# Attention and depthwise convolution block followed by a product-key expert layer

A Trainium2 kernel in Tile, and a series of changes to it. Each change is traced through the code, then its result is given.

The first stage normalises and transposes the input, projects it with three-term hi/lo matmuls, applies rotary scaling, and queues the 31-tap convolution steps in `ct_v` and `ct_p`. The second stage runs 64 attention units, one head of one 128-row tile each, and fits side work into named slots: `slot` resumes one generator at a time, taking waiting output projections from `pend` first and convolution work from `convq` otherwise. Attention and convolution projections are both added into `X`, and the later stages score product keys, pick the top 16, and add gathered or dense expert rows to `X` before a final normalisation. Buffers are slots of tagged pools, and a tile's first write waits for a free slot of its tag. Dependencies between engines are tracked from the tiles each instruction reads and writes.

## The inputs

The reference program's inputs, by name, type and shape:

~~~text
x: float32 [1, 1024, 1024]
norm1_g: float32 [1024]
w_in: float32 [1024, 1792]
q_norm_g: float32 [64]
k_norm_g: float32 [64]
conv_dw: float32 [31, 1, 512]
conv_b: float32 [512]
conv_ln_g: float32 [512]
conv_ln_b: float32 [512]
w_out: float32 [1024, 1024]
norm2_g: float32 [1024]
peer_wq: float32 [1024, 2048]
peer_keys: float32 [2, 128, 128]
peer_u: float32 [16384, 1024]
peer_v: float32 [16384, 1024]
final_g: float32 [1024]
~~~

## The kernel

This version passes the check below. Parts that the changes do not touch are left out, as marked.

~~~python
from contextlib import ExitStack
import numpy as np
import concourse.bass as bass
import concourse.tile as tile
from concourse import mybir
import concourse._compat as _compat
def _warn_once_fixed(msg, *args, **kwargs):
    kwargs.pop("level", None)
_compat.warn_once_per_call_stack = _warn_once_fixed
_compat.log.warn_once_per_call_stack = _warn_once_fixed
try:
    import concourse.bass as _b
    _b.log.warn_once_per_call_stack = _warn_once_fixed
except Exception:
    pass
F32 = mybir.dt.float32
F32R = mybir.dt.float32r
BF = mybir.dt.bfloat16
I32 = mybir.dt.int32
U32 = mybir.dt.uint32
AF = mybir.ActivationFunctionType
ALU = mybir.AluOpType
AX = mybir.AxisListType
PSUM = bass.MemoryType.PSUM
RIGHT = "right"
DRAM = bass.MemoryType.DRAM
P = 128
D = 1024
T = 1024
NT = T // P
DC = D // P
NH = 8
HD = 64
CW = 31
PAD = (CW - 1) // 2
NCT = 4
PH = 8
NK = 128
KK = 16
EPS = 1e-6
NEG = -3.4028234663852886e38
NB = [KK // (a + 1) for a in range(KK)]
NCAND = sum(NB)
NG = 3
TB = 32
GCH = 4
NPERS = 4
K0 = 40
WIN = 2
NVI = 5
KW = 3.5
KB = 1.6
MAN = True
NROW = 5
PGAT = 0
RB = 4
NACT = 0
RH = 4
CP1 = 4
CP2 = 3
CV2 = 2
def peer_block(tc, I, out, dbg=None):
    nc = tc.nc
    ctx = ExitStack()
    V, A, G, PE, SY = nc.vector, nc.scalar, nc.gpsimd, nc.tensor, nc.sync
    def f(ap):
        return ap.bitcast(F32)
    def bc(ap, n, axis):
        s = list(ap.shape)
        return ap.unsqueeze(axis).to_broadcast(s[:axis] + [n] + s[axis:])
    def row(name):
        a = I[name]
        return bass.AP(tensor=a.tensor, offset=a.offset, ap=[[0, P], [1, a.shape[-1]]])
    def chain(*gens):
        for g_ in gens:
            yield from g_
    const = ctx.enter_context(tc.tile_pool(name="const", bufs=1))
    small = ctx.enter_context(tc.tile_pool(name="small", bufs=4))
    dram = ctx.enter_context(tc.tile_pool(name="dram", bufs=1, space=DRAM))
    ident = const.tile([P, P], F32, name="ident")
    SY.dma_start(ident[:], I["ident"])
    ones = const.tile([P, P], F32, name="ones")
    V.memset(ones[:], 1.0)
    mhalf = const.tile([P, 16], F32, name="mhalf")
    V.memset(mhalf[:], -0.5)
    def rpow(dst, src, n, scale):
        m = small.tile([P, 16], F32, name="rp")
        G.tensor_scalar(m[:, :n], src, scale, EPS, op0=ALU.mult, op1=ALU.add)
        G.tensor_tensor(dst, m[:, :n], mhalf[:, :n], op=ALU.pow)
    def rms_scale(src, junk):
        ss = small.tile([P, 1], F32, name="ss")
        A.activation(junk, src, AF.Square, accum_out=ss[:])
        rs = small.tile([P, 1], F32, name="rs")
        rpow(rs[:], ss[:], 1, 1.0 / D)
        return rs
    def split(hi, lo, src, hi_eng=A, lo_eng=V):
        if hi_eng is A:
            A.copy(hi, src)
        else:
            hi_eng.tensor_copy(hi, src)
        lo_eng.tensor_tensor(lo, src, f(hi), op=ALU.subtract)
    def mm3(ps, ah, al, bh, bl, start, stop):
        PE.matmul(ps, ah, bh, start=start, stop=False)
        PE.matmul(ps, ah, bl, start=False, stop=False)
        PE.matmul(ps, al, bh, start=False, stop=stop)
    with ExitStack() as fr:
        qk = fr.enter_context(tc.tile_pool(name="qk", bufs=1))
        Q = qk.tile([P, NT, NH * HD], F32, name="Q")
        KP = qk.tile([P, 2, T], F32R, name="KP")
        VV = qk.tile([P, NT, 2 * HD], F32, name="VV")
        cw = qk.tile([P, NCT, CW], F32, name="cw")
        cvec = qk.tile([P, 3, NCT], F32, name="cvec")
        y = [qk.tile([P, T], F32, name=f"y{c}") for c in range(NCT)]
        cv = fr.enter_context(tc.tile_pool(name="cv", bufs=4))
        cm_ = fr.enter_context(tc.tile_pool(name="cm", bufs=1))
        hp = [None] * NCT
        def taps_v(c):
            V.tensor_scalar(y[c][:], hp[c][:, 0:T], cw[:, c, 0:1], cvec[:, 0, c:c + 1], op0=ALU.mult, op1=ALU.add)
            yield
            for w in range(1, CW):
                V.scalar_tensor_tensor(y[c][:], hp[c][:, w:w + T], cw[:, c, w:w + 1], y[c][:],
                                       op0=ALU.mult, op1=ALU.add)
                yield
        def taps_p(c):
            A.activation(y[c][:], hp[c][:, 0:T], AF.Identity, bias=cvec[:, 0, c:c + 1], scale=cw[:, c, 0:1])
            yield
            for w in range(1, CW):
                for o in (0, 512):
                    m = cm_.tile([P, 512], F32, name="cm", tag="cm", bufs=2)
# ... lines 130 to 132 left out
        class Steps:
            def __init__(self):
                self.q = []
            def add(self, gen):
                self.q.append(gen)
            def adv(self, n):
                while n > 0 and self.q:
                    if next(self.q[0], "end") == "end":
                        self.q.pop(0)
                    else:
                        n -= 1
        ct_v, ct_p = Steps(), Steps()
        with ExitStack() as st:
            a_ = st.enter_context(tc.tile_pool(name="A", bufs=1))
            ps = st.enter_context(tc.tile_pool(name="psA", bufs=2, space=PSUM))
            st.enter_context(tc.manual_schedule())
            g1 = a_.tile([P, D], F32, name="g1", tag="wqkv", bufs=8)
            gq = a_.tile([P, 4, HD], F32, name="gq")
            HT = [[a_.tile([P, 4, 512], F32R, name=f"HT{p}_{i}") for i in range(4)] for p in range(2)]
            raws = {}
            def hT(p, dc, t0, n):
                th, o = divmod(t0, 512)
                return HT[p][th * 2 + dc // 4][:, dc % 4, o:o + n]
            def load(key):
                r = a_.tile([P, D], F32, name="h", tag="h", bufs=RH)
                if key[0] == "x":
                    SY.dma_start(r[:], I["x"][key[1] * P:(key[1] + 1) * P, :])
                elif key[0] == "ag":
                    SY.dma_start(r[:].rearrange("p (c n) -> p c n", c=DC), I["w_ag"][key[1]])
                else:
# ... lines 163 to 166 left out
            order += [("q", j) for j in range(DC)]
            ol = dict(i=0)
            def more(n=1):
                for _ in range(n):
                    if ol["i"] < len(order):
                        load(order[ol["i"]])
                        ol["i"] += 1
            def prep_a(t):
                h = raws[("x", t)]
                jk = a_.tile([P, D], BF, name="jk", tag="jk", bufs=2)
                rs = rms_scale(h[:], jk[:])
                V.scalar_tensor_tensor(h[:], h[:], rs[:], g1[:], op0=ALU.mult, op1=ALU.mult)
            def prep_b(t):
                h = raws.pop(("x", t))
                th, o = divmod(t * P, 512)
                for q4 in range(2):
                    pt = ps.tile([P, 4, P], F32, name="ptA", tag="t", bufs=4)
                    for j in range(4):
                        dc = q4 * 4 + j
                        PE.transpose(pt[:, j, :], h[:, dc * P:(dc + 1) * P], ident[:])
                    split(HT[0][th * 2 + q4][:, :, o:o + P], HT[1][th * 2 + q4][:, :, o:o + P], pt[:])
                more()
            WAG, WQ, PA = {}, {}, {}
            def wsplit_ag(b, lo_eng=V):
                raw = raws.pop(("ag", b))
                hl = [a_.tile([P, DC, P], F32R, name="wag", tag="wqkv", bufs=8) for _ in range(2)]
                split(hl[0][:], hl[1][:], raw[:].rearrange("p (c n) -> p c n", c=DC), lo_eng=lo_eng)
                WAG[b] = hl
                more()
            def wsplit_q(j, lo_eng):
                if j % 2 == 0:
                    WQ[j // 2] = [a_.tile([P, 2, 768], F32R, name=f"wq{p}{j}", tag="wqkv", bufs=8) for p in range(2)]
                hl = WQ[j // 2]
                raw = raws.pop(("q", j))
                split(hl[0][:, j % 2, :], hl[1][:, j % 2, :], raw[:, :768], lo_eng=lo_eng)
                more()
            def ag_mm(c, th, k):
                if k == 1:
                    PA[c, th] = ps.tile([P, 2, 512], F32, name="pa", tag="big", bufs=2)
                w = WAG[k * NCT + c]
                for dc in range(DC):
                    mm3(PA[c, th][:, k, :], w[0][:, dc, :], w[1][:, dc, :],
                        hT(0, dc, th * 512, 512), hT(1, dc, th * 512, 512), dc == 0, dc == DC - 1)
            def ag_sg(c, th):
                sg = a_.tile([P, 512], F32, name="sg", tag="jk", bufs=2)
                A.activation(sg[:], PA[c, th][:, 1, :], AF.Sigmoid)
                PA[c, th] = (PA[c, th], sg)
            def ag_mul(c, th):
                pa, sg = PA.pop((c, th))
                if th == 0:
                    hp[c] = cv.tile([P, T + 2 * PAD], F32, name=f"hp{c}", tag="hp")
                    V.memset(hp[c][:, :PAD], 0.0)
                    V.memset(hp[c][:, PAD + T:], 0.0)
                V.tensor_tensor(hp[c][:, PAD + th * 512:PAD + (th + 1) * 512], pa[:, 0, :], sg[:], op=ALU.mult)
            PK, PQ, NQ, KR = {}, {}, {}, {}
            def kv_mm(t, dcs=range(DC)):
                if dcs[0] == 0:
                    PK[t] = ps.tile([P, 512], F32, name="pkv", tag="t", bufs=4)
                for dc in dcs:
                    for s3 in range(3):
                        PE.matmul(PK[t][:, :256], hT((0, 0, 1)[s3], dc, t * P, P), WQ[dc // 2][(0, 1, 0)[s3]][:, dc % 2, 512:768],
                                  start=dc == 0 and s3 == 0, stop=dc == DC - 1 and s3 == 2)
            def q_mm(t, dcs=range(DC)):
                if dcs[0] == 0:
                    PQ[t] = ps.tile([P, 2, 512], F32, name="pq", tag="big", bufs=2)
                for dc in dcs:
                    for s3 in range(3):
                        PE.matmul(PQ[t][:, 0, :], hT((0, 0, 1)[s3], dc, t * P, P), WQ[dc // 2][(0, 1, 0)[s3]][:, dc % 2, 0:512],
                                  start=dc == 0 and s3 == 0, stop=dc == DC - 1 and s3 == 2)
            RP = {}
            def rope_ld(t):
                r = a_.tile([P, 4, HD], F32, name="rope", tag="rope", bufs=2)
                SY.dma_start(r[:, 0:2, :], I["rope"][t])
                RP[t] = r
            def rope_w(t):
                r = RP[t]
                for cs in range(2):
                    G.tensor_tensor(r[:, 2 + cs, :], r[:, cs, :], gq[:, 2 + cs, :], op=ALU.mult)
                for cs in range(2):
                    G.tensor_tensor(r[:, cs, :], r[:, cs, :], gq[:, cs, :], op=ALU.mult)
            def norm1(t, src, nh, tag):
                sq = a_.tile([P, nh * HD], F32, name="sq", tag=tag, bufs=RH if tag == "h" else 3)
                A.activation(sq[:], src, AF.Square)
                ss = small.tile([P, 10], F32, name="ss10")
                V.tensor_reduce(ss[:, :nh], sq[:].rearrange("p (h d) -> p h d", d=HD), axis=AX.X, op=ALU.add)
                rs10 = small.tile([P, 10], F32, name="rs10")
                rpow(rs10[:, :nh], ss[:, :nh], nh, 1.0 / HD)
                NQ[t, nh] = rs10
            def norm2(t, src, nh, tag, cs, dst):
                rs10 = NQ.pop((t, nh))
                rope = RP[t]
                n = a_.tile([P, nh, HD], F32, name="h", tag=tag, bufs=RH if tag == "h" else 3)
                V.tensor_tensor(n[:], src.rearrange("p (h d) -> p h d", d=HD), bc(rs10[:, :nh], HD, 2), op=ALU.mult)
                t2 = a_.tile([P, nh, HD], F32, name="t2", tag=tag, bufs=RH if tag == "h" else 3)
                for half in range(2):
                    o = t2[:].rearrange("p h (a b c) -> p h a b c", a=2, b=2)[:, :, :, half, :]
                    i0 = n[:].rearrange("p h (a b c) -> p h a b c", a=2, b=2)[:, :, :, 1 - half, :]
                    i1 = rope[:, cs + 1, :].rearrange("p (a b c) -> p a b c", a=2, b=2)[:, :, half, :]
                    V.tensor_tensor(o, i0, bc(i1, nh, 1), op=ALU.mult)
                G.tensor_tensor(n[:], n[:], bc(rope[:, cs, :], nh, 1), op=ALU.mult)
                G.tensor_tensor(dst, n[:], t2[:], op=ALU.add)
            def k1(t):
                norm1(t, PK[t][:, 0:128], 2, "nk")
                A.copy(VV[:, t, :], PK[t][:, 128:256])
            def k2(t):
                kr = a_.tile([P, 2, HD], F32, name="kr", tag="kr", bufs=2)
                norm2(t, PK.pop(t)[:, 0:128], 2, "nk", 2, kr[:])
                KR[t] = kr
            def k3(t):
                kr = KR.pop(t)
                kd = a_.tile([P, 2, 2, HD], F32, name="kd", tag="kd", bufs=1)
                V.tensor_copy(kd[:], bc(kr[:], 2, 2))
                pk = ps.tile([P, 4, P], F32, name="pk", tag="t", bufs=4)
                for kv in range(2):
                    PE.transpose(pk[:, kv, :], kd[:, kv].rearrange("p a b -> p (a b)"), ident[:])
                dst = KP[:, :, t * P:(t + 1) * P]
                A.copy(dst, pk[:, 0:2, :])
                V.tensor_tensor(dst[HD:], pk[HD:, 0:2, :], f(dst[HD:]), op=ALU.subtract)
            def q1(t):
                norm1(t, PQ[t][:, 0, :], 8, "h")
            def q2(t):
                norm2(t, PQ.pop(t)[:, 0, :], 8, "h", 0, Q[:, t, :].rearrange("p (h d) -> p h d", d=HD))
                RP.pop(t)
            more(2)
# ... lines 291 to 332 left out
            for ci_, c in enumerate(seq):
                nb_ = [4 + seq[ci_ + 1], seq[ci_ + 1]] if ci_ < 2 else []
                for th in range(2):
                    for k in (1, 0):
# ... lines 337 to 347 left out
                        if k == 0:
                            ag_sg(c, th)
                            ct_v.adv(1)
                            ag_mul(c, th)
                            ct_v.adv(2)
                        else:
                            ct_v.adv(3)
                        ct_p.adv(CP1)
                WAG.pop(c), WAG.pop(c + 4)
                (ct_p if ci_ == 0 else ct_v).add((taps_p if ci_ == 0 else taps_v)(c))
            lo4, hi4 = range(0, 4), range(4, 8)
            rope_ld(0)
            rope_ld(1)
            for t in (0, 1):
                kv_mm(t, lo4)
                q_mm(t, lo4)
            for j in range(4, 8):
                wsplit_q(j, V if j % 2 == 0 else G)
            for t in (0, 1):
                kv_mm(t, hi4)
                q_mm(t, hi4)
            def tile_ew(t):
                rope_w(t)
                k1(t)
                q1(t)
                k2(t)
                ct_v.adv(CV2)
                q2(t)
                ct_p.adv(CP2)
                if t + 2 < NT:
                    rope_ld(t + 2)
            tile_ew(0)
            for t in range(2, NT):
                if t < 6:
                    kv_mm(t)
                    k3(t - 2)
                    q_mm(t)
                    tile_ew(t - 1)
                elif t == 6:
                    kv_mm(6)
                    k3(4)
                    tile_ew(5)
                    kv_mm(7)
                    k3(5)
                    q_mm(6)
                    rope_w(6)
                    k1(6)
                    k2(6)
                    rope_w(7)
                    k1(7)
                    k2(7)
                    k3(6)
                else:
                    q1(6)
                    q_mm(7)
                    k3(7)
                    q2(6)
                    ct_v.adv(2)
                    q1(7)
                    q2(7)
        if dbg is not None and "Q" in dbg:
            SY.dma_start(dbg["Q"], Q[:])
            SY.dma_start(dbg["KP"], f(KP[:]))
# ... lines 411 to 413 left out
        xp = ctx.enter_context(tc.tile_pool(name="xp", bufs=1, side=RIGHT))
        X = xp.tile([P, NT, D], F32, name="X")
        with ExitStack() as st:
            b_ = st.enter_context(tc.tile_pool(name="B", bufs=1))
            ps = st.enter_context(tc.tile_pool(name="psB", bufs=1, space=PSUM))
            st.enter_context(tc.manual_schedule())
            def side_bank(name):
                return ps.tile([P, 512], F32, name=name, tag="x", bufs=1)
            def layernorm_steps():
                avg = b_.tile([P, P], F32, name="avg")
                V.memset(avg[:], 1.0 / 512)
                vv = small.tile([P, NT], F32, name="vv")
                for th in range(2):
                    s_ = slice(th * 512, th * 512 + 512)
                    yield "p"
                    pm = side_bank("pm")
                    for c in range(NCT):
                        PE.matmul(pm[:], avg[:], y[c][:, s_], start=c == 0, stop=c == NCT - 1)
                    sqs = []
                    for c in range(NCT):
                        yield "c" if c % 2 == 0 else "q"
                        V.tensor_tensor(y[c][:, s_], y[c][:, s_], pm[:], op=ALU.subtract)
                        q_ = b_.tile([P, 512], F32, name="csq", tag="csq", bufs=4)
                        A.activation(q_[:], y[c][:, s_], AF.Square)
                        sqs.append(q_)
                    yield "p"
                    pv = side_bank("pv")
                    for t4 in range(4):
                        for c in range(NCT):
                            PE.matmul(pv[:, 2 * t4:2 * t4 + 2], sqs[c][:, t4 * P:(t4 + 1) * P], ones[:, 0:2],
                                      start=c == 0, stop=c == NCT - 1)
                    yield "c"
                    V.tensor_copy(vv[:, th * 4:th * 4 + 4], pv[:, 0:8].rearrange("p (a b) -> p a b", b=2)[:, :, 0])
                rv = small.tile([P, NT], F32, name="rv")
                rpow(rv[:], vv[:], NT, 1.0 / 512)
                for th in range(2):
                    s_ = slice(th * 512, th * 512 + 512)
                    yield "c"
                    dgs = []
                    for t4 in range(4):
                        dg = b_.tile([P, P], F32, name="dg", tag="dg", bufs=4)
                        V.tensor_scalar(dg[:], ident[:], rv[:, th * 4 + t4:th * 4 + t4 + 1], None, op0=ALU.mult)
                        dgs.append(dg)
                    yield "p"
                    pr = side_bank("pr")
                    for t4 in range(4):
                        PE.matmul(pr[:, t4 * P:(t4 + 1) * P], ones[:], dgs[t4][:], start=True, stop=True)
                    for c in range(NCT):
                        yield "c" if c % 2 == 0 else "q"
                        V.tensor_tensor(y[c][:, s_], y[c][:, s_], pr[:], op=ALU.mult)
                for th in range(2):
                    s_ = slice(th * 512, th * 512 + 512)
                    yield "c"
                    for c in range(NCT):
                        A.activation(y[c][:, s_], y[c][:, s_], AF.Silu, bias=cvec[:, 2, c:c + 1], scale=cvec[:, 1, c:c + 1])
            WO = {}
            def wo_load(c):
                raw = b_.tile([P, D], F32, name="woraw", tag="woraw", bufs=2)
                SY.dma_start(raw[:], I["w_out"][c])
                WO[c] = raw
            def wo_split(c, pool, tag, bufs, lo_eng=G):
                hl = [pool.tile([P, D], F32R, name=f"wo{c}{p}", tag=tag, bufs=bufs) for p in range(2)]
                split(hl[0][:], hl[1][:], WO[c][:], lo_eng=lo_eng)
                WO[c] = hl
            def outproj(t, src):
                mT = [b_.tile([P, 4, P], F32R, name=f"mT{p}", tag=f"mT{p}", bufs=2) for p in range(2)]
                if src is None:
                    c0 = 4
                    for c in range(NCT):
                        if c % 2 == 0:
                            yield "q"
                        split(mT[0][:, c, :], mT[1][:, c, :], y[c][:, t * P:(t + 1) * P])
                else:
                    c0 = 0
                    yield "p"
                    pt = ps.tile([P, 4, P], F32, name="pmT", tag="x", bufs=1)
                    for j in range(4):
                        PE.transpose(pt[:, j, :], src[:, j * P:(j + 1) * P], ident[:])
                    yield "c"
                    split(mT[0][:], mT[1][:], pt[:])
                for n0 in (0, 512):
                    yield "p"
                    po = side_bank("pwo")
                    for c in range(4):
                        mm3(po[:], mT[0][:, c, :], mT[1][:, c, :], WO[c0 + c][0][:, n0:n0 + 512], WO[c0 + c][1][:, n0:n0 + 512],
                            c == 0, c == 3)
                    yield "c"
                    V.tensor_tensor(X[:, t, n0:n0 + 512], X[:, t, n0:n0 + 512], po[:], op=ALU.add)
            def wo_conv():
                yield "q"
                wo_load(6)
                wo_load(7)
                yield "q"
                wo_split(6, cv, "hp", 4)
                yield "q"
                wo_split(7, cv, "hp", 4)
            units = [(t, h) for t in range(NT) for h in range(NH)]
            NU = len(units)
            QD, qT, Pm_, PT_, sums_, po_, S_ = {}, {}, {}, {}, {}, {}, {}
            pend = []
            convq = []
            side = dict(gen=None, need=None, started=False)
            def slot(s):
                if side["gen"] is None:
                    if not pend and not convq:
                        return
                    side["gen"] = (pend or convq).pop(0)
                    side["need"] = next(side["gen"])
                if side["need"] == s:
                    side["need"] = next(side["gen"], None)
                    if side["need"] is None:
                        side["gen"] = None
            def qd_copy(g):
                t, h = units[4 * g]
                qd = b_.tile([P, 4, 2, HD], F32, name="qd", tag="qd", bufs=2)
                A.copy(qd[:], bc(Q[:, t, h * HD:(h + 4) * HD].rearrange("p (h d) -> p h d", d=HD), 2, 2))
                QD[g] = qd
            def qt_make(g):
                qd = QD.pop(g)
                pt = ps.tile([P, 4, P], F32, name="ptq", tag="pt", bufs=2)
                for j in range(4):
                    PE.transpose(pt[:, j, :], qd[:, j].rearrange("p a b -> p (a b)"), ident[:])
                qh = b_.tile([P, 4, P], F32R, name="qh", tag="qh", bufs=2)
                ql = b_.tile([P, 4, P], F32R, name="ql", tag="ql", bufs=2)
                split(qh[:], ql[:], pt[:])
                qT[g] = (qh, ql)
            def s_mm(u):
# ... lines 541 to 543 left out
                S = ps.tile([P, T], F32, name="S", tag="S", bufs=2)
                for n0 in (0, 512):
                    PE.matmul(S[:, n0:n0 + 512], qh[:, h % 4, :], KP[:, kv, n0:n0 + 512], start=True, stop=False)
                    PE.matmul(S[:, n0:n0 + 512], ql[:, h % 4, :], KP[:, kv, n0:n0 + 512], start=False, stop=True)
                S_[u] = S
            def s_exp(u):
                t, h = units[u]
                S = S_.pop(u)
                if h == 0:
                    sums_[t] = small.tile([P, NH], F32, name="sums")
                mx = small.tile([P, 1], F32, name="mx")
                V.tensor_reduce(mx[:], S[:], axis=AX.X, op=ALU.max, negate=True)
                Pm = b_.tile([P, T], F32, name="Pm", tag="Pm", bufs=2)
                A.activation(Pm[:], S[:], AF.Exp, bias=mx[:], accum_out=sums_[t][:, h:h + 1])
                Pm_[u] = Pm
            def p_tr(u):
                Pm = Pm_.pop(u)
                PT = b_.tile([P, NT, P], F32, name="PT", tag="PT", bufs=2)
                for q4 in range(2):
                    pt = ps.tile([P, 4, P], F32, name="ptP", tag="pt", bufs=2)
# ... lines 564 to 570 left out
            def pv(u):
                t, h = units[u]
                kv = h // (NH // 2)
                PT = PT_.pop(u)
                if h == 0:
                    po_[t] = ps.tile([P, NH * HD], F32, name="po", tag="po", bufs=1)
# ... lines 577 to 580 left out
                if h == NH - 1:
                    rz = small.tile([P, NH], F32, name="rz")
                    V.reciprocal(rz[:], sums_[t][:])
                    mo = b_.tile([P, NH, HD], F32, name="mo", tag="mo", bufs=2)
# ... lines 585 to 598 left out
            for u in range(NU + 1):
# ... lines 600 to 602 left out
                g = (u + 4) // 4
                if u % 4 == 0 and 4 * g < NU:
                    qd_copy(g)
                if u + 2 < NU:
                    s_mm(u + 2)
                if u % 4 == 1 and 4 * g < NU and (u + 3) // 4 == g:
                    qt_make(g)
                slot("p")
# ... lines 611 to 618 left out
                ct_v.adv(1)
                if u % 2 == 0:
                    ct_p.adv(1)
                if not ct_v.q and not ct_p.q and not side["started"]:
                    side["started"] = True
                    convq += [layernorm_steps(), wo_conv()] + [outproj(t, None) for t in range(NT)]
                slot("q")
            while side["gen"] is not None or pend or convq:
                for s in "cpq":
                    slot(s)
            if dbg is not None and "y" in dbg:
                for c in range(NCT):
                    SY.dma_start(dbg["y"][c], y[c][:])
    if dbg is not None and "x2" in dbg:
        SY.dma_start(dbg["x2"].rearrange("(t p) d -> p t d", p=P), X[:])
    if dbg is not None and dbg.get("stop") == "front":
        for t in range(NT):
            SY.dma_start(out[t * P:(t + 1) * P, :], X[:, t, :])
        ctx.close()
        return
    ND = NT - NG
    TD = ND * P
    SD = dram.tile([NT, P, 2 * PH, NK], F32, name="SD")
    GD = dram.tile([max(TD // TB, 1), P, NK, TB], F32, name="GD")
    HDm = dram.tile([K0, P, TD], F32, name="HDm")
    HND = dram.tile([max(NG, 1), P, D], F32, name="HND")
    gp = ctx.enter_context(tc.tile_pool(name="gp", bufs=1))
    h_ = ExitStack()
    hp_ = h_.enter_context(tc.tile_pool(name="hnp", bufs=1))
    HN = [hp_.tile([P, DC, TD], F32R, name=f"HN{p}") for p in range(2)]
    u_ = ExitStack()
    tk = u_.enter_context(tc.tile_pool(name="tk", bufs=1))
    up = u_.enter_context(tc.tile_pool(name="up", bufs=1))
    psu = u_.enter_context(tc.tile_pool(name="psU", bufs=1, space=PSUM))
    ge, gg = {}, {}
    iota = tk.tile([P, NK], F32, name="iota")
    SY.dma_start(iota[:], I["iota"])
    keys = up.tile([P, 2, NK], F32, name="keys")
    SY.dma_start(keys[:], I["keysT"])
    HG = [up.tile([P, DC, NG * P], F32R, name=f"HG{p}") for p in range(2)] if NG else None
    def hnorm(t, wp, g2):
        h = wp.tile([P, D], F32, name="hn", tag="hn", bufs=2)
# ... lines 661 to 667 left out
        for q4 in range(2):
            pt = psu.tile([P, 4, P], F32, name="ptH", tag="g", bufs=2)
# ... lines 670 to 672 left out
    with tc.tile_pool(name="wp", bufs=1) as wp:
        g2 = wp.tile([P, D], F32, name="g2")
# ... lines 675 to 677 left out
    gb = u_.enter_context(tc.tile_pool(name="gb", bufs=1))
# ... lines 679 to 682 left out
    def wload(b):
        if b < len(blocks):
            raw = up.tile([P, DC, P], F32, name="wqr", tag="raw", bufs=2)
            SY.dma_start(raw[:], I["peer_wq"][blocks[b][1]])
            wst["raw", b] = raw
    def wsplit(b):
        if b < len(blocks):
            hi = up.tile([P, DC, P], F32R, name="wqh", tag="uh", bufs=2)
            lo = up.tile([P, DC, P], F32R, name="wql", tag="ul", bufs=2)
            split(hi[:], lo[:], wst.pop(("raw", b))[:], lo_eng=G)
            wst["w", b] = (hi, lo)
    def wmat(b):
        (src, o, t0, n), blk = blocks[b]
        N = n * P
        hi, lo = wst.pop(("w", b))
        pq = psu.tile([P, 2, 512], F32, name="pqT", tag="h", bufs=2)
        for dc in range(DC):
            mm3(pq[:, 0, :N], hi[:, dc, :], lo[:, dc, :], src[0][:, dc, o * P:o * P + N],
                src[1][:, dc, o * P:o * P + N], dc == 0, dc == DC - 1)
        wst["pq", b] = pq
    def wevac(b):
        if 0 <= b < len(blocks):
            N = blocks[b][0][3] * P
            qt = up.tile([P, 512], F32, name="qt", tag="qt", bufs=2)
            A.copy(qt[:, :N], wst.pop(("pq", b))[:, 0, :N])
            wst["qt", b] = qt
    def wscore(b):
        if 0 <= b < len(blocks):
            (src, o, t0, n), blk = blocks[b]
            qt = wst.pop(("qt", b))
            sp = psu.tile([P, 4, NK], F32, name="sp", tag="s", bufs=2)
            for j in range(n):
                PE.matmul(sp[:, j, :], qt[:, j * P:(j + 1) * P], keys[:, blk % 2, :], start=True, stop=True)
            wst["sp", b] = sp
    def wstore(b):
        if 0 <= b < len(blocks):
            (src, o, t0, n), blk = blocks[b]
            so = up.tile([P, 4, NK], F32, name="so", tag="so", bufs=1)
            A.copy(so[:, :n, :], wst.pop(("sp", b))[:, :n, :])
            A.dma_start(SD[t0:t0 + n, :, blk, :].rearrange("t p n -> p t n"), so[:, :n, :])
    def top16(src, n, vals, idx):
        V.max(vals[:, 0:8], src)
        V.max_index(idx[:, 0:8], vals[:, 0:8], src)
        r = tk.tile([P, NK], F32, name="mr", tag="mr", bufs=2)
        V.match_replace(r[:, :n], vals[:, 0:8], src, NEG)
        V.max(vals[:, 8:16], r[:, :n])
        V.max_index(idx[:, 8:16], vals[:, 8:16], r[:, :n])
    TT, VI, SS = {}, {}, {}
    def sload(t, hd):
        s_ = tk.tile([P, 2, NK], F32, name="s", tag="s", bufs=3)
        SY.dma_start(s_[:], SD[t, :, 2 * hd:2 * hd + 2, :])
        SS[t, hd] = s_
    def topk1(t, hd):
        if hd == 0:
            VI[t] = (tk.tile([P, 2, PH, KK], F32, name="v12", tag="v12", bufs=NVI),
                     tk.tile([P, 2, PH, KK], U32, name="ix", tag="ix", bufs=NVI))
        v, ix = VI[t]
        s_ = SS.pop((t, hd))
        for half in range(2):
            top16(s_[:, half, :], NK, v[:, half, hd, :], ix[:, half, hd, :])
    def topk2(t):
        v, ix = VI.pop(t)
        xf = tk.tile([P, 2, PH, KK], F32, name="xf", tag="xf", bufs=1)
        V.tensor_copy(xf[:], ix[:])
        V.tensor_scalar(xf[:, 0], xf[:, 0], float(NK), None, op0=ALU.mult)
        cs = tk.tile([P, PH, NCAND], F32, name="cs", tag="cs", bufs=1)
        ci = tk.tile([P, PH, NCAND], F32, name="ci", tag="ci", bufs=1)
# ... lines 750 to 762 left out
        tv = tk.tile([P, PH, KK], F32, name="tv", tag="tv", bufs=1)
        pi = tk.tile([P, PH, KK], U32, name="pi", tag="pi", bufs=1)
# ... lines 765 to 768 left out
        pf = tk.tile([P, PH, KK], F32, name="pf", tag="pf", bufs=1)
        V.tensor_copy(pf[:], pi[:])
        d = tk.tile([P, PH, KK], F32, name="d", tag="d", bufs=1)
        V.tensor_tensor(d[:], tv[:], tv[:, :, 0:1].to_broadcast([P, PH, KK]), op=ALU.subtract)
        A.activation(d[:], d[:], AF.Exp)
        e = tk.tile([P, PH, KK], F32, name="e", tag="e", bufs=1)
        eqs = {}
        def diff(hd):
            if hd < PH:
                eqs[hd] = tk.tile([P, KK, NCAND], F32, name="eq", tag="eq", bufs=2)
                io = iota[:, :NCAND].unsqueeze(1).to_broadcast([P, KK, NCAND])
                G.tensor_tensor(eqs[hd][:], bc(pf[:, hd, :], NCAND, 2), io, op=ALU.subtract)
# ... lines 781 to 789 left out
        z = small.tile([P, PH], F32, name="z")
        V.tensor_reduce(z[:], d[:], axis=AX.X, op=ALU.add)
        rz = small.tile([P, PH], F32, name="rz2")
        V.reciprocal(rz[:], z[:])
        pool = gp if t < NG else tk
        g = pool.tile([P, PH * KK], F32, name=f"g{t}" if t < NG else "g", **({} if t < NG else dict(tag="g", bufs=1)))
        V.tensor_tensor(g[:].rearrange("p (h k) -> p h k", h=PH), d[:], bc(rz[:], KK, 2), op=ALU.mult)
        ei = pool.tile([P, PH * KK], I32, name=f"ei{t}" if t < NG else "ei", **({} if t < NG else dict(tag="ei", bufs=1)))
# ... lines 798 to 804 left out
        else:
            ii = tk.tile([P, 2, PH * KK], I32, name="ii", tag="ii", bufs=1)
            V.tensor_single_scalar(ii[:, 0, :], ei[:], 7, op=ALU.logical_shift_right)
            V.tensor_single_scalar(ii[:, 1, :], ei[:], NK - 1, op=ALU.bitwise_and)
            fi = tk.tile([P, 2, PH * KK], F32, name="fi", tag="fi", bufs=1)
            V.tensor_copy(fi[:], ii[:])
            pt = psu.tile([P, 3, P], F32, name="ptT", tag="s", bufs=2)
            for j, a in enumerate((fi[:, 0, :], fi[:, 1, :], g[:])):
                PE.transpose(pt[:, j, :], a, ident[:])
            tr = tk.tile([P, 3, P], F32, name="tr", tag="tr", bufs=3)
# ... lines 815 to 818 left out
    def gprep(g):
        t, q = NG + g // 32, g % 32
        tr = TT[t]
        o1 = gb.tile([P, 4, NK], F32, name="o1", tag="o1", bufs=2)
        o2 = gb.tile([P, 4, NK], F32, name="o2", tag="o2", bufs=2)
# ... lines 824 to 829 left out
    def gmat(g):
        o1, o2 = onehot.pop(g)
        pg = psu.tile([P, 4, NK], F32, name="pg", tag="g", bufs=2)
        for j in range(4):
            PE.matmul(pg[:, j, :], o2[:, j, :], o1[:, j, :], start=True, stop=True)
        gps[g] = pg
    def gevac(g):
        pg = gps.pop(g)
        b, q = divmod(g, TB // 4)
        if q == 0:
            gblk[b] = [gb.tile([P, NK // 2, TB], F32, name="gblk", tag="gblk", bufs=3) for _ in range(2)]
# ... lines 841 to 846 left out
    class Gather:
        def __init__(self):
            self.seq = [(ph, t, k) for t in range(NG) for ph in (0, 1) for k in range(P)]
            self.ni = self.nc = 0
            self.rows = {}
            self.hh, self.aa = {}, {}
        def issue(self):
            ph, t, k = self.seq[self.ni]
            r = rp.tile([P, D], F32, name="rows", tag="rows", bufs=NROW)
            G.indirect_dma_start(out=r[:], out_offset=None, in_=I["peer_v" if ph else "peer_u"],
                                 in_offset=bass.IndirectOffsetOnAxis(ap=ge[t][:, k:k + 1], axis=0))
            self.rows[self.ni] = r
            self.ni += 1
        def adv(self, n=1):
            for _ in range(n):
                if self.nc >= len(self.seq):
                    return
                while self.ni < len(self.seq) and self.ni < self.nc + NROW:
                    self.issue()
                ph, t, k = self.seq[self.nc]
                r = self.rows.pop(self.nc)
                self.nc += 1
                if ph == 0:
                    if k == 0:
                        self.h = rp.tile([P, D], F32, name="hng", tag="hng", bufs=1)
                        SY.dma_start(self.h[:], HND[t])
                        self.hh[t] = gp.tile([P, P], F32, name=f"hh{t}")
                    jk = rp.tile([P, D], BF, name="gjk", tag="gjk", bufs=1)
                    V.scalar_tensor_tensor(jk[:], r[:], 1.0, self.h[:], op0=ALU.mult, op1=ALU.mult,
                                           accum_out=self.hh[t][:, k:k + 1])
                    if k == P - 1:
                        aa = gp.tile([P, P], F32, name=f"aa{t}")
                        A.activation(aa[:], self.hh[t][:], AF.Gelu_apprx_tanh)
                        V.tensor_tensor(aa[:], aa[:], gg[t][:], op=ALU.mult)
                        self.aa[t] = aa
                else:
                    V.scalar_tensor_tensor(X[:, t, :], r[:], self.aa[t][:, k:k + 1], X[:, t, :], op0=ALU.mult, op1=ALU.add)
    gat = Gather()
    ngat = NG * 256
    SW = (TD // 2 if TD > 512 else TD)
    segs = [(a, min(a + SW, TD)) for a in range(0, TD, SW)]
    UW = {}
    RAW = {}
    def uload(i, pool, bufs):
        raw = pool.tile([P, DC, P], F32, name="ur", tag="raw", bufs=bufs)
        SY.dma_start(raw[:], I["peer_uT"][i])
        RAW["u", i] = raw
    def usplit(i, pool):
        raw = RAW.pop(("u", i))
        uh = pool.tile([P, DC, P], F32R, name="uh", tag="uh", bufs=2)
        ul = pool.tile([P, DC, P], F32R, name="ul", tag="ul", bufs=2)
        split(uh[:], ul[:], raw[:], lo_eng=G if (i % 2 or i < K0) else V)
        UW[i] = (uh, ul)
    def useg(i, hps, d0, d1):
        uh, ul = UW[i]
        for dc in range(d0, d1):
            for st3 in range(3):
                for j, (a, b) in enumerate(segs):
                    PE.matmul(hps[:, j, :b - a], (uh, uh, ul)[st3][:, dc, :], HN[(0, 1, 0)[st3]][:, dc, a:b],
                              start=dc == 0 and st3 == 0, stop=dc == DC - 1 and st3 == 2)
        if d1 == DC:
            UW.pop(i)
    def gelu_(hps, pool):
        ho = pool.tile([P, TD], F32, name="ho", tag="ho", bufs=2)
        A.activation(ho[:].rearrange("p (a b) -> p a b", a=len(segs)), hps[:, :len(segs), :SW], AF.Gelu_apprx_tanh)
        return ho
    ND_A = cuts[0][1]
# ... lines 914 to 923 left out
    def kprefetch():
        n1 = sum(1 for k in klist[:ks["i"]] if k[0] == "1")
        while ks["sl"] < len(ones_) and ks["sl"] < n1 + 2 and (ks["b"] >= ones_[ks["sl"]][3] or ks["b"] >= len(blocks) + 4):
            sload(*ones_[ks["sl"]][1:3])
            ks["sl"] += 1
# ... lines 929 to 950 left out
    def kadv(us):
        ks["credit"] = min(ks["credit"] + us, 6.0)
        while ks["credit"] > 0:
            c = kstep()
            if c is None:
                return
            ks["credit"] -= c
    gs_ = dict(g=0)
    NGRP = ND * P // 4
    def gready(g):
        return g < NGRP and NG + g // 32 in TT
    def gpe():
        g = gs_["g"]
        if g in onehot:
            gmat(g)
            return True
        return False
# ... lines 968 to 977 left out
    with tc.manual_schedule():
# ... lines 979 to 1001 left out
        def ustep():
# ... lines 1003 to 1006 left out
            if sg == 0:
                ust["hps"] = psu.tile([P, 2, 512], F32, name="hps", tag="h", bufs=2)
# ... lines 1009 to 1037 left out
    rp = ctx.enter_context(tc.tile_pool(name="rp", bufs=1, side=RIGHT))
    with ExitStack() as vs:
        vp = vs.enter_context(tc.tile_pool(name="vp", bufs=1))
        psv = vs.enter_context(tc.tile_pool(name="psV", bufs=1, space=PSUM))
        def final(t):
            o = rp.tile([P, D], F32, name="o", tag="rows", bufs=NROW)
            rs = rms_scale(X[:, t, :], o[:])
            V.scalar_tensor_tensor(o[:], X[:, t, :], rs[:], gf[:], op0=ALU.mult, op1=ALU.mult)
            SY.dma_start(out[t * P:(t + 1) * P, :], o[:])
# ... lines 1047 to 1049 left out
        acc = [psv.tile([P, 512], F32, name=f"acc{j}") for j in range(len(pers))]
        HT_ = TD // 2
        NB2 = HT_ // TB
        gl = {}
        CH = {}
        AL = {}
        HO = {}
        def gload(i):
            for hf in range(2):
                gl[i, hf] = vp.tile([P, NB2, GCH, TB], F32, name="gl", tag="gl", bufs=3)
                SY.dma_start(gl[i, hf][:], GD[hf * NB2:(hf + 1) * NB2, :, i:i + GCH, :].rearrange("b p i t -> p b i t"))
        def vload(i):
            raw = vp.tile([P, D], F32, name="vr", tag="raw", bufs=RB)
            SY.dma_start(raw[:], I["peer_v"][i * P:(i + 1) * P, :])
            RAW["v", i] = raw
        def vsplit(i):
            raw = RAW.pop(("v", i))
            vh = vp.tile([P, D], F32R, name="vh", tag="vh", bufs=WIN + 1)
            vl = vp.tile([P, D], F32R, name="vl", tag="vl", bufs=WIN + 1)
            split(vh[:], vl[:], raw[:], lo_eng=G)
            CH[i] = (*AL[i], vh, vl)
        def hload(i):
            if i < K0:
                ho = vp.tile([P, TD], F32, name="ho", tag="ho", bufs=2)
                SY.dma_start(ho[:], HDm[i])
                HO[i] = ho
        def amake(i, mid=lambda: None):
# ... lines 1077 to 1080 left out
            ah = vp.tile([P, TD], F32R, name="ah", tag="ah", bufs=WIN + 1)
            al = vp.tile([P, TD], F32R, name="al", tag="al", bufs=WIN + 1)
# ... lines 1083 to 1086 left out
        def loads(i, u):
            if u < NK and u >= K0:
                uload(u, vp, RB)
            if i < NK:
                if i % GCH == 0:
                    gload(i)
                hload(i)
                vload(i)
        last = [-1] * len(rot)
        HP = {}
        def rotate(w, i):
# ... lines 1098 to 1102 left out
            pr = psv.tile([P, 512], F32, name="prot", tag="r", bufs=2)
# ... lines 1104 to 1115 left out
        for i in range(NK):
# ... lines 1117 to 1140 left out
            if hasu:
                HP[i + 2] = psv.tile([P, 2, 512], F32, name="hps", tag="h", bufs=1)
# ... lines 1143 to 1151 left out
        gf = rp.tile([P, D], F32, name="gf", tag="rows", bufs=NROW)
# ... lines 1153 to 1163 left out
def host_arrays(inputs):
# ... lines 1165 to 1183 left out
    r["iota"] = np.tile(np.arange(NK, dtype=np.float32), (P, 1))
# ... lines 1185 to 1190 left out
    C = np.concatenate([cs, cs], -1).reshape(T, HD)
    S = np.concatenate([-sn, sn], -1).reshape(T, HD)
    r["rope"] = c(np.stack([C, S], axis=1).reshape(NT, P, 2, HD))
    return r
def kernel(**inputs):
# ... lines 1196 to 1199 left out
    aps = {n: nc.dram_tensor(n, a.shape, mybir.dt.from_np(a.dtype), kind="ExternalInput").ap() for n, a in arrays.items()}
    out = nc.dram_tensor("out", (T, D), F32, kind="ExternalOutput").ap()
# ... lines 1202 to 1206 left out
~~~

## The check

Each version is built for the chip and then run in the instruction-level simulator with its race detector on. The run must end, and the outputs must be finite and agree with the reference within bounds. A version can fail by a data race (a PSUM bank conflict among them), a semaphore race, a deadlock, NaN or inf, wrong values, a read of memory that it has not written, or a refusal by the build. The simulator fills memory that was never written with NaN and refuses most reads of bytes that still belong to an earlier tile. Tile gives a tile its slot at its first write; tiles of one tag take their slots in the order in which the code first writes them, while other ready work may be reordered; a deadlock over slots is found when the kernel is built.

## Change 1, to the kernel above

~~~diff
--- before.py
+++ after.py
@@ -57,7 +57,7 @@
 NACT = 0
 RH = 4
 CP1 = 4
-CP2 = 3
+CP2 = 1
 CV2 = 2
 def peer_block(tc, I, out, dbg=None):
     nc = tc.nc
@@ -241,9 +241,9 @@
             def rope_w(t):
                 r = RP[t]
                 for cs in range(2):
-                    G.tensor_tensor(r[:, 2 + cs, :], r[:, cs, :], gq[:, 2 + cs, :], op=ALU.mult)
+                    V.tensor_tensor(r[:, 2 + cs, :], r[:, cs, :], gq[:, 2 + cs, :], op=ALU.mult)
                 for cs in range(2):
-                    G.tensor_tensor(r[:, cs, :], r[:, cs, :], gq[:, cs, :], op=ALU.mult)
+                    V.tensor_tensor(r[:, cs, :], r[:, cs, :], gq[:, cs, :], op=ALU.mult)
             def norm1(t, src, nh, tag):
                 sq = a_.tile([P, nh * HD], F32, name="sq", tag=tag, bufs=RH if tag == "h" else 3)
                 A.activation(sq[:], src, AF.Square)
@@ -417,7 +417,12 @@
             b_ = st.enter_context(tc.tile_pool(name="B", bufs=1))
             ps = st.enter_context(tc.tile_pool(name="psB", bufs=1, space=PSUM))
             st.enter_context(tc.manual_schedule())
+            alt = dict(n=0, on=False)
             def side_bank(name):
+                if alt["on"]:
+                    alt["n"] += 1
+                    if alt["n"] % 2:
+                        return ps.tile([P, 512], F32, name=name, tag="po", bufs=1)
                 return ps.tile([P, 512], F32, name=name, tag="x", bufs=1)
             def layernorm_steps():
                 avg = b_.tile([P, P], F32, name="avg")
@@ -616,13 +621,13 @@
                     wo_split(u, b_, "wo", 12)
                     if u + 2 < 6:
                         wo_load(u + 2)
-                ct_v.adv(1)
-                if u % 2 == 0:
-                    ct_p.adv(1)
+                ct_v.adv(1 + u % 2)
+                ct_p.adv(1)
                 if not ct_v.q and not ct_p.q and not side["started"]:
                     side["started"] = True
                     convq += [layernorm_steps(), wo_conv()] + [outproj(t, None) for t in range(NT)]
                 slot("q")
+            alt["on"] = True
             while side["gen"] is not None or pend or convq:
                 for s in "cpq":
                     slot(s)
~~~

The change lowers `CP2`, moves the `rope_w` multiplies to the vector engine, advances the convolution taps faster in the attention loop, and lets `side_bank` alternate between tags "po" and "x" in the closing drain loop. Two things are to be checked: whether `ct_v.q` and `ct_p.q` are both empty in time for `convq` to be filled, and whether the last `po_` tile is released before `side_bank` reuses "po".

`taps_v` yields 31 times per channel, so three channels in `ct_v` make 93 steps. Over `u` = 0 to 64 the call `ct_v.adv(1 + u % 2)` asks for 65 + 32 = 97, after 14 more from six `ct_v.adv(CV2)` calls and one `ct_v.adv(2)`. `taps_p` has one opening step and 30 taps in two halves, at most 61 steps. `ct_p.adv(1)` runs 65 times, after six steps through `CP2` and at least 32 through `CP1`. Both queues run dry inside the loop, and the test after the calls fills `convq`.

`alt["on"] = True` stands after the `for u in range(NU + 1)` loop, so during the units every `side_bank` tile has tag "x". The `po_[t]` tiles belong to `pv`, a step of those units. A later "po" tile has the same 2 KiB size, and its first write waits until the last `po_` reads are done. Apart from side work issued earlier, those reads can wait on side work only for one of the two `mo` slots, and `slot` serves `pend` first each time a `convq` generator ends. In the drain one generator runs at a time and issues the readers of `pm`, `pv`, `pr` or `pwo` before it asks for another bank, so neither single slot can wait on itself.

Verdict: it passes the check.

Result: the version passed the check.

## Change 2, to the kernel above

~~~diff
--- before.py
+++ after.py
@@ -499,7 +499,8 @@
                             c == 0, c == 3)
                     yield "c"
                     V.tensor_tensor(X[:, t, n0:n0 + 512], X[:, t, n0:n0 + 512], po[:], op=ALU.add)
-            def wo_conv():
+            def conv_steps():
+                yield from layernorm_steps()
                 yield "q"
                 wo_load(6)
                 wo_load(7)
@@ -507,21 +508,32 @@
                 wo_split(6, cv, "hp", 4)
                 yield "q"
                 wo_split(7, cv, "hp", 4)
+                for t in range(NT):
+                    yield from outproj(t, None)
             units = [(t, h) for t in range(NT) for h in range(NH)]
             NU = len(units)
             QD, qT, Pm_, PT_, sums_, po_, S_ = {}, {}, {}, {}, {}, {}, {}
             pend = []
-            convq = []
-            side = dict(gen=None, need=None, started=False)
+            side = dict(gen=None, need=None, conv=None, started=False)
             def slot(s):
                 if side["gen"] is None:
-                    if not pend and not convq:
+                    if pend:
+                        side["gen"] = pend.pop(0)
+                    elif side["conv"] is not None:
+                        side["gen"] = side["conv"]
+                        if side["need"] is None and side["started"]:
+                            side["need"] = side["cneed"]
+                    else:
                         return
-                    side["gen"] = (pend or convq).pop(0)
-                    side["need"] = next(side["gen"])
+                    if side["need"] is None:
+                        side["need"] = next(side["gen"])
+                        if side["gen"] is side["conv"]:
+                            side["started"] = True
                 if side["need"] == s:
                     side["need"] = next(side["gen"], None)
                     if side["need"] is None:
+                        if side["gen"] is side["conv"]:
+                            side["conv"] = None
                         side["gen"] = None
             def qd_copy(g):
                 t, h = units[4 * g]
@@ -619,11 +631,10 @@
                 ct_v.adv(1)
                 if u % 2 == 0:
                     ct_p.adv(1)
-                if not ct_v.q and not ct_p.q and not side["started"]:
-                    side["started"] = True
-                    convq += [layernorm_steps(), wo_conv()] + [outproj(t, None) for t in range(NT)]
+                if not ct_v.q and not ct_p.q and not side["started"] and side["conv"] is None:
+                    side["conv"] = conv_steps()
                 slot("q")
-            while side["gen"] is not None or pend or convq:
+            while side["gen"] is not None or pend or side["conv"] is not None:
                 for s in "cpq":
                     slot(s)
             if dbg is not None and "y" in dbg:
~~~

The change joins the layernorm, the last weight splits and the convolution output projections into one generator, `conv_steps`, held in `side["conv"]` in place of the list `convq`. Two things are to be checked: whether `side["cneed"]` has been set on every path where `slot` reads it, and whether every `outproj` waiting in `pend` reads its `mo` tile before that tile's slot is needed again.

`side["cneed"]` is read only if `side["gen"]` is `None` while `side["conv"]` is set and `started` is true. `started` turns true at the first `next` on `conv_steps`; from there `side["gen"]` stays on it until exhaustion clears `side["conv"]`. That read is never reached.

`conv_steps` yields "q" 8 + 3 + 16 = 27 times, and a unit has one printed `slot("q")`, so it holds `side["gen"]` for at least 27 units, or until the loop ends, while `pend` is not consulted. `nb_` names a next channel only for `ci_ < 2`; three passes of 12 steps and 14 later ones leave at most 43 of 93 `ct_v` steps, so it is ready by `u` = 43, before units 47, 55 and 63 end the last three tiles. One `mo` arrives per eight units: three, against `bufs=2`.

V's write of the third `mo` waits for the `PE.transpose` readers of an `outproj` still in `pend`, issued after `conv_steps`. Under `tc.manual_schedule()` V issues its instructions in the order written: later `mT[1]` splits and `pwo` adds stay behind that write. The `mm3` groups stop, both `mT0` slots stay held, a third `mT0` waits, and PE never reaches the transposes.

Verdict: it deadlocks.

Result: the version deadlocked.

~~~text
DeadlockException: Deadlock detected!
Tile mo_4384 (needed by I-4385, InstTensorTensor from kernel.py::597) is waiting for a slot of tag 'mo' (without tag= or offset=, a tile's tag is its name) of pool 'B' (bufs=2); all of that tag's slots are held by mo_3804, mo_4136.
Tile mT0_4456 (needed by I-4458, InstTensorCopy from kernel.py::98) is waiting for a slot of tag 'mT0' (without tag= or offset=, a tile's tag is its name) of pool 'B' (bufs=2); all of that tag's slots are held by mT0_4347, mT0_4418.
If the tiles on a line above must be live at the same time, raise bufs= for their tag or give some of them another tag.
  line 1213, in kernel: with tile.TileContext(nc) as tc:
~~~

## Change 3, to the kernel above

~~~diff
--- before.py
+++ after.py
@@ -57,7 +57,7 @@
 NACT = 0
 RH = 4
 CP1 = 4
-CP2 = 3
+CP2 = 1
 CV2 = 2
 def peer_block(tc, I, out, dbg=None):
     nc = tc.nc
@@ -616,9 +616,8 @@
                     wo_split(u, b_, "wo", 12)
                     if u + 2 < 6:
                         wo_load(u + 2)
-                ct_v.adv(1)
-                if u % 2 == 0:
-                    ct_p.adv(1)
+                ct_v.adv(1 + u % 2)
+                ct_p.adv(1)
                 if not ct_v.q and not ct_p.q and not side["started"]:
                     side["started"] = True
                     convq += [layernorm_steps(), wo_conv()] + [outproj(t, None) for t in range(NT)]
~~~

The change lowers `CP2` from 3 to 1 and advances `ct_v` and `ct_p` more often in the attention loop. Two things are to be checked: whether both tap queues are empty by the last pass of the loop so that `convq` is filled, and whether every tap on `y[c]` is issued before `layernorm_steps` reads it.

`ct_p` receives the generator of `ci_ == 0`: one opening step and 30 taps in two halves, at most 61 steps. `seq[ci_ + 1]` is read for `ci_` 0 and 1, so at least two passes follow, each with four `ct_p.adv(CP1)` calls of 4, giving 32. Six `tile_ew` calls add 6 through `CP2`, and the loop over `u` = 0 to 64 adds 65, in all 103. `ct_v` holds 31 steps per channel, 93 for three, and `ct_v.adv(1 + u % 2)` alone asks for 97. The call after a generator's last step pops it, so both queues empty inside the loop and `convq` is filled.

`layernorm_steps()` enters `convq` only under `not ct_v.q and not ct_p.q`. A generator leaves its queue only when `next` returns "end", which happens after its last tap has been issued. The body of `layernorm_steps` starts later still, when `slot` first calls `next` on it. Its `PE.matmul(pm[:], avg[:], y[c][:, s_], ...)` therefore follows all 31 taps of every `y[c]` in the code, and the tracked read of `y[c]` waits for those writes.

Verdict: it passes the check.

Result: the version passed the check.

## Change 4, on top of change 1

~~~diff
--- before.py
+++ after.py
@@ -621,8 +621,9 @@
                     wo_split(u, b_, "wo", 12)
                     if u + 2 < 6:
                         wo_load(u + 2)
-                ct_v.adv(1 + u % 2)
-                ct_p.adv(1)
+                ct_v.adv(1)
+                if u % 2 == 0:
+                    ct_p.adv(1)
                 if not ct_v.q and not ct_p.q and not side["started"]:
                     side["started"] = True
                     convq += [layernorm_steps(), wo_conv()] + [outproj(t, None) for t in range(NT)]
~~~

The change returns the attention loop to one `ct_v` step per unit and one `ct_p` step per two units, while `CP2` stays at 1. Two things are to be checked: whether `ct_v.q` and `ct_p.q` are both empty by the last unit so that `convq` is filled, and whether the "po" tiles of `side_bank` are first written only after the last `po_` tile is released.

`ct_p` holds the generator of `ci_ == 0`, at most 61 steps counting both halves of 30 taps. At least two later passes over `seq` issue 2 × 4 × 4 = 32 of them, the six `tile_ew` calls 6, and the even units from 0 to 64 another 33, in all 71. For `ct_v`, passes `ci_` 1 and 2 queue 62 steps; pass 2 issues 12, `ct_v.adv(CV2)` 12, the `t == 7` branch 2 and the units 65, in all 91. A fourth channel as one more entry in `seq` would make that 93 steps against 103, and one queued before the passes 93 against 115. Each queue has calls left to pop its last generator, so the test fills `convq` within the loop.

`alt["on"] = True` is set after that loop. Until then `side_bank` returns only tag "x", and the one "po" slot serves `po_[t]`, which is made in `pv` and used by the units. The first "po" tile of the drain comes after all of them in the code, and with `bufs=1` its first write waits for the release of the last `po_`. Apart from side work issued earlier, `pv` can wait on side work only for one of the two `mo` slots, and `slot` serves `pend` first each time a `convq` generator ends, so that release comes.

Verdict: it passes the check.

Result: the version passed the check.

## Change 5, on top of change 1

~~~diff
--- before.py
+++ after.py
@@ -57,7 +57,7 @@
 NACT = 0
 RH = 4
 CP1 = 4
-CP2 = 1
+CP2 = 3
 CV2 = 2
 def peer_block(tc, I, out, dbg=None):
     nc = tc.nc
@@ -627,7 +627,6 @@
                     side["started"] = True
                     convq += [layernorm_steps(), wo_conv()] + [outproj(t, None) for t in range(NT)]
                 slot("q")
-            alt["on"] = True
             while side["gen"] is not None or pend or convq:
                 for s in "cpq":
                     slot(s)
~~~

The change sets `CP2` back to 3 and removes the line that sets `alt["on"]` before the drain loop. Two things are to be checked: whether the single "x" slot is released before each new `side_bank` tile is first written in the drain loop, and whether the tap queues are empty in time for `layernorm_steps` to read finished `y[c]`.

With the line gone `alt["on"]` stays `False`, and every `side_bank` call returns the single "x" slot, which `pmT` shares. `slot` takes a new generator only when `side["gen"]` is `None`, so one generator at a time uses the bank. Inside it a tile's readers come before the next request: `pm` and `pr` are each read by four `V.tensor_tensor` steps, `pv` by one `V.tensor_copy`, `pmT` by `split`, and each `pwo` by the add into `X`. None of these readers needs the following tile, so the bank is released and the next first write on PE goes ahead.

`ct_v.adv(1 + u % 2)` asks for 97 steps over 65 units, against 31 per channel and 93 for three. `ct_p` gets at least 32 through `CP1`, 6 × 3 = 18 through `CP2` and 65 in the units, against at most 61. Both are empty before the loop ends. Only then does `layernorm_steps()` enter `convq`, and an emptied queue means `next` has passed each generator's last tap, so the reads of `y[c]` depend on taps already issued.

Verdict: it passes the check.

Result: the version passed the check.

## Change 6, on top of change 1

~~~diff
--- before.py
+++ after.py
@@ -376,35 +376,49 @@
                 ct_p.adv(CP2)
                 if t + 2 < NT:
                     rope_ld(t + 2)
-            tile_ew(0)
-            for t in range(2, NT):
-                if t < 6:
-                    kv_mm(t)
-                    k3(t - 2)
-                    q_mm(t)
-                    tile_ew(t - 1)
-                elif t == 6:
-                    kv_mm(6)
-                    k3(4)
-                    tile_ew(5)
-                    kv_mm(7)
-                    k3(5)
-                    q_mm(6)
-                    rope_w(6)
-                    k1(6)
-                    k2(6)
-                    rope_w(7)
-                    k1(7)
-                    k2(7)
-                    k3(6)
-                else:
-                    q1(6)
-                    q_mm(7)
-                    k3(7)
-                    q2(6)
-                    ct_v.adv(2)
-                    q1(7)
-                    q2(7)
+            def kew(t):
+                rope_w(t)
+                k1(t)
+                k2(t)
+            def qew(t):
+                q1(t)
+                ct_v.adv(CV2)
+                q2(t)
+                ct_p.adv(CP2)
+                if t + 2 < NT:
+                    rope_ld(t + 2)
+            kv_mm(2)
+            q_mm(2)
+            kew(0)
+            qew(0)
+            for t in (3, 4):
+                kv_mm(t)
+                q_mm(t)
+                kew(t - 2)
+                k3(t - 3)
+                qew(t - 2)
+            kv_mm(5)
+            kew(3)
+            k3(2)
+            kv_mm(6)
+            qew(3)
+            q_mm(5)
+            kew(4)
+            k3(3)
+            kv_mm(7)
+            qew(4)
+            kew(5)
+            k3(4)
+            q_mm(6)
+            kew(6)
+            k3(5)
+            qew(5)
+            q_mm(7)
+            kew(7)
+            k3(6)
+            qew(6)
+            k3(7)
+            qew(7)
         if dbg is not None and "Q" in dbg:
             SY.dma_start(dbg["Q"], Q[:])
             SY.dma_start(dbg["KP"], f(KP[:]))
~~~

The change splits `tile_ew` into `kew` and `qew` and reorders the tail of the projection stage around them, with several matmul groups issued earlier. Two things are to be checked: whether each `q_mm` finds a free "big" slot given where `qew` reads the earlier `PQ` tiles, and whether `RP[t]` is loaded before `rope_w(t)` and kept until `q2(t)` has read it.

Tag "big" has two slots, and `PQ[0]` and `PQ[1]` fill them. `q_mm(2)` waits for `PQ[0]`; `kew(0)` and `qew(0)` need no PE work, so it is freed, and the slots then hold `PQ[1]` and `PQ[2]`. In the pass `t` = 3 the code issues `q_mm(3)`, `kew(1)`, `k3(0)`, `qew(1)`. `PQ[3]` needs the slot of `PQ[1]`, whose readers are `q1(1)` and `q2(1)` inside `qew(1)`.

The transposes of `k3(0)` follow `q_mm(3)` on PE. `A.copy(dst, pk[:, 0:2, :])` and the V subtract wait for those transposes, and the Square of `q1(1)` and the V multiplies of `q2(1)` follow them. Under `tc.manual_schedule()` each engine issues its instructions in the order written, and the Trainium skill's "PSUM — Partial Sum Buffer" gives program order for MATMULs and strict FIFO for ScalarE and VectorE. So `q_mm(3)` waits for `qew(1)`, `qew(1)` for `k3(0)`, and `k3(0)` for `q_mm(3)`.

The rope loads are ordered well in the code: `rope_ld(t + 2)` follows `q2(t)` and precedes `rope_w(t + 2)`. Here `q2(1)` never runs, so `rope_ld(3)` also waits, with ropes 1 and 2 in both slots.

Verdict: it deadlocks.

Result: the version deadlocked.

~~~text
DeadlockException: Deadlock detected!
Tile rope_1252 (needed by I-1253, InstDMACopy from kernel.py::239) is waiting for a slot of tag 'rope' (without tag= or offset=, a tile's tag is its name) of pool 'A' (bufs=2); all of that tag's slots are held by rope_1152, rope_947.
Tile pq_1179 (needed by I-1180, InstMatmult from kernel.py::234) is waiting for a slot of tag 'big' of pool 'psA' (bufs=2); all of that tag's slots are held by pq_1086, pq_988.
If the tiles on a line above must be live at the same time, raise bufs= for their tag or give some of them another tag.
  line 1221, in kernel: with tile.TileContext(nc) as tc:
~~~

## Change 7, to the kernel above

~~~diff
--- before.py
+++ after.py
@@ -241,9 +241,9 @@
             def rope_w(t):
                 r = RP[t]
                 for cs in range(2):
-                    G.tensor_tensor(r[:, 2 + cs, :], r[:, cs, :], gq[:, 2 + cs, :], op=ALU.mult)
+                    V.tensor_tensor(r[:, 2 + cs, :], r[:, cs, :], gq[:, 2 + cs, :], op=ALU.mult)
                 for cs in range(2):
-                    G.tensor_tensor(r[:, cs, :], r[:, cs, :], gq[:, cs, :], op=ALU.mult)
+                    V.tensor_tensor(r[:, cs, :], r[:, cs, :], gq[:, cs, :], op=ALU.mult)
             def norm1(t, src, nh, tag):
                 sq = a_.tile([P, nh * HD], F32, name="sq", tag=tag, bufs=RH if tag == "h" else 3)
                 A.activation(sq[:], src, AF.Square)
~~~

The change moves the four multiplies of `rope_w` from the GPSIMD engine to the vector engine. Two things are to be checked: whether the products written to `r[:, 2 + cs, :]` read `r[:, cs, :]` before it is overwritten in place, and whether the GPSIMD multiply in `norm2` reads `rope` only after the vector engine has written it.

`rope_ld` fills `r[:, 0:2, :]` by DMA. `rope_w` then issues four multiplies on V: two read `r[:, cs, :]` and write `r[:, 2 + cs, :]`, and two read `r[:, cs, :]` and write it in place. Both products into slices 2 and 3 stand before either overwrite in the code, and the tracked write-after-read on slices 0 and 1 keeps each overwrite behind its reader. The in-place multiplies use the same pattern for input and output, so each element is replaced by its own product. The first reads of `r` wait for the DMA that wrote it.

In `norm2` the GPSIMD multiply reads `rope[:, cs, :]`, slice 0 for queries and slice 2 for keys, while V reads slice `cs + 1`. `tile_ew` calls `rope_w(t)` before `k2(t)` and `q2(t)`, and the branch for tiles 6 and 7 does so as well. Slices 0 and 2 are now written on V and read on GPSIMD, a tracked read-after-write across engines, so a wait stands in front of the read. The tile keeps its slot until `q2(t)` has read it, and only then can `rope_ld(t + 2)` refill it.

Verdict: it passes the check.

Result: the version passed the check.
